# A change to a kernel

A Trainium2 kernel in Tile. Each change is traced through the code before it is run; then its result is given, and at the end why.

## The inputs

From the reference program:

~~~python
D_MODEL = 1024
BATCH = 1
SEQ = 512
DEPTH = 2
CHUNK = 64
N_A_LAYERS = DEPTH // 2
N_B_LAYERS = DEPTH - N_A_LAYERS
GMLP_BLOCK = 128
GMLP_WIDTH = D_MODEL
GMLP_GROUPS = 8
GMLP_GROUP_DIM = GMLP_WIDTH // GMLP_GROUPS
N_HEADS = 16
HEAD_DIM = D_MODEL // N_HEADS
LEFT_CHUNKS = 8
BAND = (LEFT_CHUNKS + 1) * CHUNK
PAD = LEFT_CHUNKS * CHUNK
REL_CLIP = 128
REL_SIZE = 2 * REL_CLIP + 1
D_FF = ((8 * D_MODEL // 3 + 127) // 128) * 128
CONV_WIDTH = 3
EPS = 1e-6
NEG_INF = -1e30
DEPTH_2 = 1
HEAD_DIM_2 = 64
FOX_HEADS = D_MODEL // 2 // HEAD_DIM_2
RWKV_HEADS = D_MODEL // 2 // HEAD_DIM_2
FOX_WIDTH = FOX_HEADS * HEAD_DIM_2
RWKV_WIDTH = RWKV_HEADS * HEAD_DIM_2
D_MIX = FOX_WIDTH + RWKV_WIDTH
Q_BLOCK = 128
RMS_EPS = 1e-6
LNX_EPS = 64e-5
DECAY_LORA = max(32, int(round(1.8 * D_MODEL ** 0.5 / 32)) * 32)
ICLR_LORA = max(32, int(round(1.8 * D_MODEL ** 0.5 / 32)) * 32)
GATE_LORA = max(32, int(round(0.6 * D_MODEL ** 0.8 / 32)) * 32)
FOX_COLS = sum(FOX_SPLITS)
def setup_inputs(seed=0):
    out = dict(first_inputs(seed))
    for name, value in second_inputs(seed + 1).items():
        if name != "x":
            out[name + "_2"] = value
    return out
def setup_inputs(seed=0):
    import zlib
    import numpy as np
    out = dict(_drawn_inputs(seed))
    spreads = {}
    factors = {'kv_norm_g': 3.061,
     'b_norm_g': 5.455,
     'norm1_g_2': 3.347,
     'fox_qn_g_2': 7.299,
     'fox_kn_g_2': 8.0,
     'fox_on_g_2': 18.885,
     'rw_decay_up_2': 8.0,
     'rw_a0_2': 3.077,
     'rw_iclr_up_2': 3.083,
     'rw_lnx_g_2': 21.804,
     'rw_lnx_b_2': 24.329,
     'final_g_2': 7.917,
     'norm2_g_2': 3.243}
    for name, (base, spread) in spreads.items():
        noise = np.random.default_rng([zlib.crc32(name.encode()), seed]).standard_normal(out[name].shape)
        drawn = base * np.exp(spread * noise) if base else spread * noise
        out[name] = __import__('jax').numpy.asarray(drawn.astype(out[name].dtype))
    for name, factor in factors.items():
        out[name] = (out[name] * factor).astype(out[name].dtype)
    return out
~~~

## The kernel

This version passes the check below. Parts that the changes do not touch are left out, as marked.

~~~python
from contextlib import ExitStack
import collections
import concourse.bass as bass
import concourse.tile as tile
from concourse import mybir
F32 = mybir.dt.float32
F32R = mybir.dt.float32r
BF16 = mybir.dt.bfloat16
I32 = mybir.dt.int32
AF = mybir.ActivationFunctionType
ALU = mybir.AluOpType
AX = mybir.AxisListType
PSUM = bass.MemoryType.PSUM
DRAM = bass.MemoryType.DRAM
S = 512
D = 1024
KD = D // 128
NT = S // 128
# ... lines 19 to 22 left out
        self.pools, self.n, self.all, self.i = (first, second), n, n + m, 0
    def tile(self, *a, **k):
        pool = self.pools[self.i % self.all >= self.n]
        self.i += 1
        return pool.tile(*a, **k)
class Builder:
# ... lines 29 to 35 left out
    def pool(self, **kw):
        if kw.get("space") is not DRAM:
            kw["reuse_waits"] = "tile"
        return self.tc.tile_pool(**kw)
# ... lines 40 to 43 left out
    def op(self, dt=F32R, name="op"):
        return self.ops.tile([128, S], dt, name=name, tag="op")
    def split(self, src, name="sp", pool=None):
        nc = self.nc
        pool = pool or self.ops
        hi, lo = (pool.tile([128, S], F32R, name=name + x, tag="op") for x in "hl")
        nc.scalar.copy(hi, src)
        nc.vector.tensor_sub(lo, src, hi)
        return hi, lo
# ... lines 53 to 58 left out
    def weights(self, w, k0, nk, c0, cn, gain=None, later=None):
        nc = self.nc
        raw = self.wp.tile([128, self.wsz], F32, name="wraw", tag="wraw", bufs=self.rawb)
# ... lines 62 to 84 left out
    def dense(self, w, krow0, xs, c0, cn, evac, gain=None, groups=None):
# ... lines 86 to 88 left out
        for gn in groups or [min(512, cn - g) for g in range(0, cn, 512)]:
# ... lines 90 to 94 left out
            for part in parts:
                for (k0, kn) in self.ksplit(nk, gn):
                    if k0 not in wts:
                        wts[k0] = self.weights(w, krow0 + k0, kn, c0 + g0, gn, gain)
                    wt = wts[k0]
                    for m in range(nm):
                        mc = min(128, gn - m * 128)
                        for k in range(kn):
# ... lines 103 to 105 left out
                            first, last = (k0 + k == 0), (k0 + k == nk - 1)
# ... lines 107 to 114 left out
    def dense_tok(self, w, xs, c0, evac, gain=None, early=None):
# ... lines 116 to 118 left out
        for (k0, kn) in self.ksplit(nk, 512):
            wt = early.pop(0) if early else self.weights(w, k0, kn, c0, 512, gain)
            for t in range(NT):
                tt = slice(t * 128, t * 128 + 128)
                for k in range(kn):
                    wh, wl = wt[k]
                    xh, xl = xs[k0 + k]
                    first, last = (k0 + k == 0), (k0 + k == nk - 1)
# ... lines 127 to 147 left out
        ps = self.ps.tile([128, S], F32, name="rs", tag="rs", bufs=1)
# ... lines 149 to 165 left out
    def residual2(self, m, ps, part=slice(0, S)):
# ... lines 167 to 183 left out
    def setup(self, keep):
# ... lines 185 to 193 left out
        rows = self.tmp.tile([128, 128], F32, name="rows0", tag="t")
# ... lines 195 to 248 left out
    def load_x(self):
# ... lines 250 to 263 left out
        for m in range(KD):
# ... lines 265 to 268 left out
            hi, lo, raw = parts[m]
# ... lines 270 to 272 left out
    def gmlp(self):
# ... lines 274 to 276 left out
        xs = self.xs0
# ... lines 278 to 333 left out
    def zeros(self):
        nc = self.nc
        self.xdr = self.dram.tile([8 * NT, 128, 2, 128], F32, name="xdr")
        self.racc = [self.dram.tile([S, D], F32, name=f"racc{i}") for i in range(2)]
# ... lines 338 to 345 left out
    def ffn(self, l):
# ... lines 347 to 351 left out
        xs = [self.split_scaled(self.hT[k], self.colt[:, self.cols["f_norm_g"][0] + 8 * l + k:][:, :1]) for k in range(KD)]
# ... lines 353 to 365 left out
        for h in range(2):
            acts = [None] * 11
            for m0, mn in ((0, 4), (4, 4), (8, 3)):
# ... lines 369 to 376 left out
                c0 = (h * 11 + m0) * 128
# ... lines 378 to 393 left out
    def rel_bias(self):
        nc, a = self.nc, self.a
        rb = self.t("rb")[:16, :257]
# ... lines 397 to 408 left out
    def rel_tile(self, m):
        nc, sk = self.nc, self.relsk
        pitch = 128 * 512 + 512
        T = self.relT[m % 2]
# ... lines 413 to 429 left out
    def attn_qko(self):
# ... lines 431 to 434 left out
        K, Q, T, PT, pO = {}, {}, {}, {}, {}
        side, late = collections.deque(), []
# ... lines 437 to 458 left out
        def ev_k(m, ps):
# ... lines 460 to 462 left out
            def part(j):
# ... lines 464 to 467 left out
        def ev_q(m, ps):
            q = self.t("q")
            nc.vector.scalar_tensor_tensor(q, ps, -0.125, rstd, op0=ALU.mult, op1=ALU.mult)
            Q[m] = [[self.misc.tile([128, S], F32R, name=f"q{n}{j}", tag=f"q{n}{j}", bufs=2) for n in "hl"] for j in range(2)]
            def part(j, x):
# ... lines 473 to 476 left out
        def weights(ws):
            raw = self.wp.tile([128, self.wsz], F32, name="wraw", tag="wraw", bufs=self.rawb)
# ... lines 479 to 481 left out
            def part(r, h, l, g):
# ... lines 483 to 497 left out
        def scores(m, i, js):
            W = (i + 1) * 128
# ... lines 500 to 507 left out
            P = self.t("P")[:, :n * W].rearrange("p (j w) -> p j w", j=n)
# ... lines 509 to 518 left out
        def transposed(m, i, js, P, st):
            W = (i + 1) * 128
# ... lines 521 to 590 left out
        units = [(m, i, js) for m in range(KD) for i in range(NT) for js in (((0, 1),) if i < 2 else ((0,), (1,)))]
        P = {}
# ... lines 593 to 654 left out
    def final_begin(self):
# ... lines 656 to 662 left out
        self.p1, self.p2 = (self.ps.tile([128, S], F32, name=n, tag=n, bufs=1) for n in ("rs", "rs2"))
        G = self.G1 = self.gains("norm1_g_2", 1)
        f, _ = self.cols["final_norm_g"]
        nc.vector.tensor_mul(G, G, self.colt[:, f:f + KD])
        self.xs, self.y1 = [], []
# ... lines 668 to 679 left out
    def final_x(self, part, y):
        nc = self.nc
        sh, G = self.mod[:, 0:KD], self.G1
        for k in range(KD):
            if len(self.xs) == k:
                self.xs.append([self.opsx.tile([128, S], F32R, name=n, tag="op") for n in ("nmh", "nml")])
# ... lines 686 to 694 left out
        for part, y in zip(self.HALVES, self.y1):
# ... lines 696 to 740 left out
    def head_sums(self, src, tag, bufs=2, n=S):
# ... lines 742 to 744 left out
    def mixed(self, i, ps, dst, n=128):
# ... lines 746 to 750 left out
    def zdense(self, cols, evac, w="w_in_2", xs=None):
        n = sum(c for _, c in cols)
        wt = self.wpiece(cols, w)
# ... lines 754 to 756 left out
    def wpiece(self, cols, w):
# ... lines 758 to 760 left out
        raw, hi, lo = (self.zw.tile([128, KD, 128], F32 if i == 0 else F32R, name=x, tag=x, bufs=2)
                       for i, x in enumerate(("zraw", "zhi", "zlo")))
        o = 0
        for c0, c in cols:
# ... lines 765 to 769 left out
    def zmm(self, ps, wt, n, xs, ks, first=True, last=True, part=slice(0, S)):
# ... lines 771 to 778 left out
        tag, bufs = self.mmtags[self.nmm % len(self.mmtags)]
        self.nmm += 1
        return self.ps.tile([128, S], F32, name="mm", tag=tag, bufs=bufs)
    def rwkv_lora(self, R):
# ... lines 783 to 792 left out
        def ev(ps):
            wa = R.tile([128, S], F32, name="wa", tag="k")
# ... lines 795 to 809 left out
    def rwkv_pair(self, m, R):
# ... lines 811 to 814 left out
        T = lambda n, b=1: R.tile([128, S], F32, name=n, tag=n, bufs=b)
# ... lines 816 to 854 left out
        at, bt, kt, kn = T("at"), T("bt"), T("kt"), T("kn")
# ... lines 856 to 883 left out
        last = nc.vector.tensor_mul(rk, hs, v)
# ... lines 885 to 926 left out
        self.P = z("P", [128, 128], 4)
    def rwkv_front(self, c, p, W, W2):
# ... lines 929 to 948 left out
        pz, px = mg[:, 0, :, :32], mg[:, 0, :, 32:]
# ... lines 950 to 953 left out
        pt = bank("pt", 3)
# ... lines 955 to 966 left out
        G = []
# ... lines 968 to 976 left out
        pz, px = mg[:, 1], mg[0:64, 2]
# ... lines 978 to 986 left out
    def rwkv_back(self, c, p, W2):
# ... lines 988 to 992 left out
        P = self.P[p]
# ... lines 994 to 999 left out
        R = W2.tile([128, 128], F32, name="R", tag="R", bufs=2)
# ... lines 1001 to 1014 left out
        py = bank("py", 1)[:, 0]
# ... lines 1016 to 1029 left out
    def rwkv_out(self, m, c0, c1):
# ... lines 1031 to 1034 left out
        T = lambda n, b=1: self.fox.tile([128, S], F32, name=n, tag=n, bufs=b)
        if n > 128:
            sv, d, sq, xe, y, n1 = (t[:, :n] for t in (T("zv", 2), T("zq", 2), T("zk", 2), T("xe"), T("y"), T("n1")))
        else:
            t1, t2 = T(("zv", "zq", "zk")[m % 3], 2), T(("xe", "y", "n1")[m % 3])
            sv, d, sq, xe, y, n1 = (t[:, i * n:(i + 1) * n] for t in (t1, t2) for i in range(3))
# ... lines 1041 to 1079 left out
        e, on, cu = (R.tile([128, S], F32, name=n, tag=n) for n in ("n1", "r", "v"))
# ... lines 1081 to 1095 left out
    def fox_z(self, m):
# ... lines 1097 to 1099 left out
        T = lambda n, b=1: self.fox.tile([128, S], F32, name=n, tag=n, bufs=b)
# ... lines 1101 to 1124 left out
    def fox_qkv(self, m):
# ... lines 1126 to 1128 left out
        T = lambda n, b=1: self.fox.tile([128, S], F32, name=n, tag=n, bufs=b)
# ... lines 1130 to 1152 left out
    def fox_att(self, m, W):
        self.mark(f"fox_att{m}")
        nc = self.nc
        T = lambda n, b=1: W.tile([128, S], F32, name=n, tag=n, bufs=b)
# ... lines 1157 to 1159 left out
        before = None
        for i, j in [(i, j) for i in range(NT) for j in range(2)] + [(None, None)]:
            if i is not None:
# ... lines 1163 to 1169 left out
                P = T("P", 2)
                nc.scalar.activation(P[:, :n], pS[:, :n], AF.Exp, bias=st[i][:, 0, j:j + 1], accum_out=st[i][:, 1, j:j + 1])
                yield 0.22 * (i + 1), 0.0
            if before:
# ... lines 1174 to 1179 left out
                PT = T("PT", 2)
# ... lines 1181 to 1199 left out
        pt = self.ps.tile([128, S], F32, name="foT", tag="fs", bufs=2)
# ... lines 1201 to 1208 left out
        live = list(range(len(streams)))
        after = {}
# ... lines 1211 to 1258 left out
        for c0, c1 in ((0, 3), (3, 4)):
# ... lines 1260 to 1262 left out
    def mix_begin(self):
        nc = self.nc
        wt = []
# ... lines 1266 to 1284 left out
    def mixing(self):
# ... lines 1286 to 1292 left out
        self.nsc = self.ndone = self.nfox = 0
        self.ys = [None] * 8
        self.ops = self.opsx
# ... lines 1296 to 1336 left out
        with ExitStack() as ms:
# ... lines 1338 to 1340 left out
            with self.pool(name="er2", bufs=self.NER2) as self.er2, self.pool(name="mp", bufs=1) as self.mp, self.pool(name="otmp", bufs=self.OT) as self.tmp:
# ... lines 1342 to 1351 left out
                self.xt = [[self.xp.tile([128, D], F32R, name=f"xt{t}{c}") for c in "hl"] for t in range(NT)]
# ... lines 1353 to 1401 left out
    ONES, PAIRS, FOURS = 16, 28, 16
    EARLY = [(e, i) for i in range(3) for e in range(4)]
    CAPS = ((0, 4, 64), (4, 8, 128), (8, 12, 96), (12, 20, 80), (20, 36, 64), (36, 48, 48), (48, 64, 32))
    def moe_consts(self):
        nc = self.nc
        M = self.mo
# ... lines 1408 to 1410 left out
        tr = M.tile([128, 128], F32, name="slot")
# ... lines 1412 to 1417 left out
        self.slot = tr
        iota(self.slot, [[1, 128]])
        self.slot1 = M.tile([128, 128], F32, name="slot1")
        nc.gpsimd.tensor_scalar(self.slot1, self.slot, 1.0, None, op0=ALU.add)
# ... lines 1422 to 1428 left out
        vals = self.vals = M.tile([128, NT, 64, 4], F32R, name="vals")
# ... lines 1430 to 1432 left out
        self.pos = M.tile([128, NT, 64], F32, name="pos")
        self.units = []
# ... lines 1435 to 1438 left out
        self.idx = M.tile([128, 64], I32, name="idx")
        self.wt = M.tile([128, nu], F32, name="wt")
        self.own = M.tile([128, 2, 4], F32, name="own")
# ... lines 1442 to 1467 left out
        G = self.gains("norm2_g_2", 4)
# ... lines 1469 to 1473 left out
        self.rb = self.mp.tile([128, 64], F32, name="rbias")
# ... lines 1475 to 1485 left out
    def moe_prep(self, lg):
        self.mark("moe_prep")
        nc, a = self.nc, self.a
        Q = self.mq
# ... lines 1490 to 1506 left out
        z, sc, sel = (Q.tile([128, NT, 64], F32, name=n) for n in ("z", "sc", "sel"))
        rr = Q.tile([128, NT, 65], F32R, name="rr")
        nc.gpsimd.tensor_scalar(rr, self.ones[:, None, :65].to_broadcast([128, NT, 65]), 0.0, None, op0=ALU.mult)
# ... lines 1510 to 1513 left out
        nc.vector.tensor_copy(rr[:, :, 0:33:32], rc[:, 4, :, None].to_broadcast([128, NT, 2]))
# ... lines 1515 to 1518 left out
        rms = Q.tile([128, S], F32R, name="rms")
        nc.scalar.copy(rms[:65], pr[:65])
        nc.vector.tensor_add(sel, sc, self.rb[:, None, :].to_broadcast([128, NT, 64]))
        m8 = Q.tile([128, NT, 8, 8], F32, name="m8", tag="m8")
        gs, g8, gm = (Q.tile([128, NT, 8], F32, name=n) for n in ("gs", "g8", "gm"))
# ... lines 1524 to 1536 left out
        nc.vector.tensor_add(s4(z), s4(sel), gm[:, :, :, None].to_broadcast([128, NT, 8, 8]))
# ... lines 1538 to 1544 left out
        maskb = Q.tile([128, NT, 64], BF16, name="maskb")
# ... lines 1546 to 1551 left out
        posu = Q.tile([128, NT, 64], F32, name="posu")
        nc.vector.scalar_tensor_tensor(posu, pp, 1.0, mask, op0=ALU.add, op1=ALU.mult)
        n = self.NSTAT
        oh = self.onehot(posu[:, :, 0:n], n, 64)
        self.oh = {0: oh}
# ... lines 1557 to 1561 left out
        key = Q.tile([64, 66], F32, name="key")
        nc.vector.tensor_copy(key[:, 65:66], pc[:64, 64:65])
        nc.vector.scalar_tensor_tensor(key[:, 0:65], pc[:64], 64.0, self.keyc[:64, 0], op0=ALU.mult, op1=ALU.subtract)
        rank = Q.tile([64, 1], F32, name="rank")
        perm = Q.tile([64, 64], F32, name="perm")
        nc.vector.tensor_scalar(perm, key[:, 0:64], key[:, 64:65], None, op0=ALU.is_gt)
        nc.vector.reduce_sum(rank, perm, axis=AX.X)
        nc.vector.tensor_scalar(perm, self.slot[:64, 0:64], rank, None, op0=ALU.is_equal)
        for t in range(NT):
            for h in range(2):
                c = slice(h * 512, (h + 1) * 512)
                ph = self.psg.tile([128, S], F32, name="ph", tag="px", bufs=2)
# ... lines 1574 to 1577 left out
                hi, lo = self.xt[t][0][:, c], self.xt[t][1][:, c]
# ... lines 1579 to 1587 left out
        ws = Q.tile([128, 2, NT], F32, name="ws")
        nc.vector.reduce_sum(ws[:, 0], wts, axis=AX.X)
        nc.vector.reciprocal(ws[:, 1], ws[:, 0])
        nc.vector.tensor_mul(wts, wts, ws[:, 1, :, None].to_broadcast([128, NT, 64]))
        nc.vector.tensor_scalar(wts, wts, 2.5, None, op0=ALU.mult)
        vals = self.vals
        nc.scalar.copy(vals[:, :, :n, 1], wts[:, :, :n])
        nc.vector.tensor_sub(vals[:, :, :n, 2], wts[:, :, :n], vals[:, :, :n, 1])
        self.early += [self.piece(*i) for i in self.EARLY[self.NER + self.NER2:]]
        early = dict(zip(self.EARLY, self.early))
        bank = lambda: self.ps.tile([128, S], F32, name="pd", tag="mm")
        hh = Q.tile([128, 2, 2, 128], F32, name="hh", tag="rms")
        mem = [(Q.tile([128, 256], F32, name="sg", tag=tag), hh[:, i], bank) for i, tag in enumerate(("m8", "sel"))]
        self.first = [dict(mem=mem[u], wt=self.wt[:, u:u + 1], whole=True, down=True, parts=[(0, 64), (64, 64)], c0=128 * u, raw=[[early[2 * u + e, i] for i in range(3)] for e in range(2)])
                      for u in range(n // 2)]
        self.xs = {0: []}
        def rows(h):
            self.xs[0].append(self.rows([(t, oh[:, t]) for t in range(NT)], h, True))
        def half(i, h):
            self.first[i]["xs"] = self.xs[0]
            self.gate_up_half(self.first[i], h)
        def turned(src):
# ... lines 1610 to 1613 left out
            nc.scalar.copy(r[:64], p[:64])
# ... lines 1615 to 1620 left out
        with self.tc.manual_schedule(engines={mybir.EngineType.PE}):
            rows(0)
            pe = self.ps.tile([128, 2, 64], F32, name="pe", tag="mm")
            for i, src in enumerate((self.pcol[:64], key[:, 65:66])):
                nc.tensor.matmul(pe[:, i], src.to_broadcast([64, 128]), perm, start=True, stop=True)
# ... lines 1626 to 1630 left out
            rows(1)
# ... lines 1632 to 1634 left out
            nc.vector.tensor_copy(self.pos, pm)
            self.slots(oh, vals[:, :, :n], n, 64, self.idx[:, :n], self.wt[:, :n // 2])
            self.gate_up(self.first[0])
            half(1, 1)
            self.hidden(self.first[0])
            pw = ordered(wT)
            nc.scalar.copy(vals[:, :, n:, 1], pw[:, :, n:])
            nc.vector.tensor_sub(vals[:, :, n:, 2], pw[:, :, n:], vals[:, :, n:, 1])
            self.gate_up(self.first[1])
            self.down(self.first[0])
            self.hidden(self.first[1])
            self.down(self.first[1])
    def overflow_list(self):
        nc = self.nc
        M = self.mx
# ... lines 1650 to 1658 left out
        nc.vector.tensor_tensor(f, cnt[:, None, :].to_broadcast([128, 4, 64]), thr, op=ALU.is_gt)
# ... lines 1660 to 1667 left out
        bc = lambda t: t[:, None, :].to_broadcast([128, 4, 64])
        for i, src in enumerate((bc(self.eid[:, 0]), bc(self.slot[:, 0:64]), thr)):
# ... lines 1670 to 1672 left out
    def overflow_rows(self):
        nc = self.nc
        pd = self.psg.tile([128, 3, 128], F32, name="pd", tag="px", bufs=2)
# ... lines 1676 to 1680 left out
    def overflow(self):
        self.mark("overflow")
        tc, nc = self.tc, self.nc
        M = self.mo
# ... lines 1685 to 1687 left out
        with tc.For_i(0, n, 1) as i:
# ... lines 1689 to 1691 left out
            nc.vector.tensor_scalar(p4, self.pos[:, :, bass.ds(r, 1)], self.ovoff[:, bass.ds(i, 1)], None, op0=ALU.subtract)
            v4 = M.tile([128, NT, 1, 4], F32R, name="ovvals")
            nc.vector.tensor_copy(v4, self.vals[:, :, bass.ds(r, 1), :])
            idx = M.tile([128, 1], I32, name="ovidx")
            wt = M.tile([128, 1], F32, name="ovwt")
            oh = self.onehot(p4, 1, 128)
            self.slots(oh, v4, 1, 128, idx, wt)
            job = dict(wt=wt, caps=[(0, 128, idx)], c0=0, parts=[(0, 128)], whole=True, down=True)
            job["raw"] = [[self.piece(bass.ds(e, 1), i) for i in range(3)]]
            job["xs"] = [self.rows([(t, oh[:, t, 0:128]) for t in range(NT)], h, True, self.big("ovx")) for h in range(2)]
            self.gate_up(job)
            self.hidden(job)
            self.down(job)
            num = M.tile([128, 1], F32, name="ovnum")
            nc.vector.tensor_copy(num, idx)
# ... lines 1707 to 1716 stand in the diff
    def slots(self, oh, vals, n, w, idx, wt, num=None):
        nc = self.nc
        u = 128 // w
        pt = self.psg.tile([128, 16, 4], F32, name="pt", tag="pt")
        for i in range(n):
            for t in range(NT):
                nc.tensor.matmul(pt[:w, i], oh[:, t, i * w:(i + 1) * w], vals[:, t, i], start=t == 0, stop=t == NT - 1)
        if u == 1:
            nc.vector.tensor_scalar(idx[:w], pt[:w, :n, 0], 1024.0, None, op0=ALU.add)
            sv = self.xp.tile([128, 2, 2], F32, name="svt", tag="svt", bufs=2)
            nc.vector.tensor_copy(sv[:, :n], pt[:, :n, 1:3])
            nc.vector.tensor_add(wt, sv[:, :n, 0], sv[:, :n, 1])
            return
        for i in range(2):
            for t in range(NT):
                nc.tensor.matmul(pt[:, 8 + u * i:8 + u * i + u], oh[:, t, i * 128:(i + 1) * 128], vals[:, t, u * i:u * i + u],
                                 start=t == 0, stop=t == NT - 1)
        nc.vector.tensor_scalar(idx[:w], pt[:w, :n, 0], 1024.0, None, op0=ALU.add)
        sv = self.xp.tile([128, 2, 4, 2], F32, name="svu", tag="svu", bufs=2)
        nc.vector.tensor_mul(sv[:, :, :u], pt[:, 8:8 + 2 * u, 1:3].rearrange("p (i j) c -> p i j c", i=2),
                             self.own[:, u // 4, None, :u, None].to_broadcast([128, 2, u, 2]))
        nc.vector.reduce_sum(wt, sv[:, :, :u], axis=AX.XY)
        if num is not None:
            nc.vector.tensor_mul(sv[:, :, :u, 0], pt[:, 8:8 + 2 * u, 0].rearrange("p (i j) -> p i j", i=2),
# ... lines 1741 to 1754 stand in the diff
        nc, a = self.nc, self.a
        eng = nc.sync
        if e is None:
            wg, wu, wd = (a[n][0] for n in ("sh_w_gate_2", "sh_w_up_2", "sh_w_down_2"))
            at = lambda w, s: w[s]
        else:
            wg, wu, wd = (a[n] for n in ("exp_w_gate_2", "exp_w_up_2", "exp_w_down_2"))
            at = (lambda w, s: w[0, e, s]) if isinstance(e, int) else (lambda w, s: w[0, e, s][0])
        if i < 2:
            raw = self.raw(pool)
            r = raw.rearrange("p (g k n) -> p k g n", g=2, k=4)
            for g, w in enumerate((wg, wu)):
                eng.dma_start(raw[:, g * 1024:g * 1024 + 1024], at(w, slice(i * 512, i * 512 + 512)).rearrange("(p k) n -> p (k n)", p=128))
        else:
            r = self.raw(pool).rearrange("p (k n) -> p k n", k=2)
            eng.dma_start(r, at(wd, slice(0, 256)).rearrange("(k p) n -> p k n", p=128))
        return r
    def wsplit(self, r, pool_lo=False):
        nc = self.nc
        hi = self.eh.tile([128, 512], F32R, name="eh", tag="eh")
        lo = self.eh.tile([128, 512], F32R, name="el", tag="el")
        nc.scalar.copy(hi, r)
# ... lines 1777 to 1781 left out
    def split_gu(self, job):
        job["gu"] = [[] for _ in job["raw"]]
        for k in range(KD):
            for gu, raw in zip(job["gu"], job["raw"]):
                gu.append(self.wsplit(raw[k // 4][:, k % 4]))
    def split_down(self, job):
        job["dn"] = [[] for _ in job["raw"]]
        for h in range(2):
            for k in range(2):
                for dn, raw in zip(job["dn"], job["raw"]):
                    dn.append(self.wsplit(raw[2][:, k, h * 512:h * 512 + 512]))
# ... lines 1793 to 1817 stand in the diff
        if h == 0:
            job["pg"] = self.psx.tile([128, 512], F32, name="pg", tag="pg")
# ... lines 1820 to 1825 stand in the diff
                    nc.tensor.matmul(job["pg"][b:b + n], x[:, c:c + n],
                                     job["raw"][j][h][:, k % 4] if whole else job["gu"][j][k][w],
                                     start=k == 0 and i == 0, stop=k == KD - 1 and (whole or i == 2))
    def gate_up(self, job):
        nc = self.nc
        if "pg" not in job:
            for h in range(2):
# ... lines 1833 to 1836 left out
        if job["wt"] is None:
            nc.vector.tensor_mul(sg, pg[:, 256:512], sg)
        else:
            nc.vector.scalar_tensor_tensor(sg, pg[:, 256:512], job["wt"], sg, op0=ALU.mult, op1=ALU.mult)
    def hidden(self, job):
# ... lines 1842 to 1846 left out
        if job["down"]:
            h = job["mem"][1] if "mem" in job else self.mj.tile([128, 2, 128], F32, name="hh", tag="hh", bufs=2)
            nc.scalar.copy(h, ph)
            job["h"] = [h]
        else:
            hh, hl = job["h"] = [self.mj.tile([128, 2, 128], F32R, name="h" + n, tag="h" + n, bufs=2) for n in "hl"]
            nc.scalar.copy(hh, ph)
            nc.vector.tensor_sub(hl, ph, hh)
    def down(self, job):
        nc = self.nc
        hs = job["h"]
        whole = job["down"]
        y = self.big("y")
        for h in range(2):
            c = slice(h * 512, h * 512 + 512)
            py = job["mem"][2]() if "mem" in job else self.psy.tile([128, 512], F32, name="py", tag="py")
            for k in range(2):
                for i, (x, w) in enumerate(((hs[0], None),) if whole else ((hs[0], 0), (hs[0], 1), (hs[1], 0))):
                    for j, (b, n) in enumerate(job["parts"]):
                        nc.tensor.matmul(py[b:b + n], x[:, k, b:b + n],
                                         job["raw"][j][2][:, k, c] if whole else job["dn"][j][2 * h + k][w],
                                         start=k == 0 and i == 0, stop=k == 1 and (whole or i == 2))
            nc.vector.tensor_mul(y[:, c], py, self.g2b[:, c])
        job["y"] = y
    def scatter(self, job, i, to=None):
        nc = self.nc
        if i < len(job["caps"]):
            to = self.racc[self.nsc % 2 if to is None else to]
            self.nsc += 1
            (b, n, idx), y = job["caps"][i], job["y"]
            nc.gpsimd.indirect_dma_start(out=to, out_offset=bass.IndirectOffsetOnAxis(ap=idx[:n], axis=0),
                                         in_=y[b:b + n], in_offset=None, bounds_check=S - 1, oob_is_err=False,
                                         compute_op=ALU.add)
    def moe(self):
        self.mark("moe")
        nc = self.nc
        self.idr = self.mx.tile([128, 384], F32R, name="idr")
        nc.vector.tensor_scalar(self.idr, self.ident[:, None, :].to_broadcast([128, 3, 128]), 0.0, None, op0=ALU.mult)
        nc.vector.tensor_copy(self.idr[:, 128:256], self.ident)
        caps = {r: c for a, b, c in self.CAPS for r in range(a, b)}
        why = "a permutation of the experts' numbers"
# ... lines 1888 to 1901 stand in the diff
            u = order[n]
            if isinstance(u, str):
                t = int(u[1])
                if t == 0:
                    self.shw = [[self.piece(None, i) for i in range(3)]]
                jobs[u] = dict(wt=None, caps=[(0, 128, self.tid[:, t:t + 1])], parts=[(0, 128)], c0=128 * (t % 2), raw=self.shw, whole=False, down=True)
                return
            rs = self.units[u]
            slots = [(128 // len(rs) * j, caps[r], self.idx[:, r:r + 1]) for j, r in enumerate(rs)]
# ... lines 1911 to 1919 stand in the diff
                e = nc.values_load(self.eidi[0:1, r:r + 1], engines=[mybir.EngineType.SP], min_val=0,
                                   max_val=self.NE - 1, skip_runtime_bounds_check_because=why)
                es.append(bass.ds(e, 1))
            raw = [[None] * 3 for _ in rs]
            whole = len(rs) > 1
# ... lines 1925 to 1937 stand in the diff
            u = order[n]
            if isinstance(u, str):
# ... lines 1940 to 1947 stand in the diff
        start(0)
        start(1)
        def unit(n, u):
            j = jobs[u]
            start(n + 2)
            j["xs"] = xs[n - n % 2]
            if u == "s0":
                self.split_gu(j)
            if isinstance(u, str):
                j["gu"] = jobs["s0"]["gu"]
            elif not j["whole"]:
                self.split_gu(j)
            late = n == len(order) - 1
            if n and not late:
                self.scatter(jobs[order[n - 1]], 0)
            if n == len(order) - 2:
# ... lines 1964 to 1966 left out
            if n % 2 == 0:
                slots(n + 2)
            gather(n - n % 2 + 2, n % 2, 0)
            if "mem" not in j:
                self.hidden(j)
            gather(n - n % 2 + 2, n % 2, 1)
            if not j["down"]:
# ... lines 1974 to 1980 stand in the diff
                self.overflow_list()
                self.fgr = self.big("fgr")[:KD, :128]
                nc.sync.dma_start(self.fgr, self.a["final_g_2"].rearrange("(k p) -> k p", p=128))
            if n == 10:
                self.overflow_rows()
                self.last_gain()
        with self.tc.manual_schedule(engines={mybir.EngineType.PE}):
            for n, u in enumerate(order):
                unit(n, u)
        j = jobs[order[-1]]
# ... lines 1991 to 1993 left out
        self.finish([(self.ysplit(jobs[order[-2 + i]]["y"]), self.hot[:, :, i * 128:(i + 1) * 128]) for i in range(2)],
                    [r[:, i * D:(i + 1) * D] for r in (self.raw() for _ in range(NT // 2)) for i in range(2)])
# ... lines 1996 to 2003 left out
    def last_begin(self):
        nc = self.nc
        self.fst = self.mj.tile([128, 4, NT], F32, name="fst")
        self.fgb = self.raw()[:, :D]
        for h in range(2):
            p = self.psg.tile([128, 4, 128], F32, name="pf", tag="px", bufs=2)
            for k in range(4):
# ... lines 2011 to 2018 stand in the diff
    def places(self, oh, num):
        for t in range(NT):
            self.nc.vector.tensor_scalar(oh[:, t], self.slot, 128.0 * t, num, op0=ALU.add, op1=ALU.is_equal)
    def ysplit(self, y):
        return [self.wsplit(y[:, 512 * h:512 * h + 512]) for h in range(2)]
    def finish(self, ys, more=None):
        nc, st = self.nc, self.fst
        banks = [(self.psg, "px"), (self.psx, "pg"), (self.psy, "py")]
        out = self.out.rearrange("b s d -> (b s) d")
# ... lines 2028 to 2034 stand in the diff
            po[t, h] = p = pool.tile([128, 512], F32, name="po", tag=tag, bufs=2)
            ops = [(oh, x) for y, oh in ys for x in y[h]]
            for i, (oh, x) in enumerate(ops):
                nc.tensor.matmul(p, oh[:, t], x, start=i == 0, stop=i == len(ops) - 1)
        def outputs(t):
            for h in range(2):
                s = self.sum[t][:, 512 * h:512 * h + 512]
                nc.vector.tensor_add(s, po[t, h], s)
        js = {}
        def other(t):
            if more:
                nc.vector.tensor_add(self.sum[t], more[t], self.sum[t])
            js[t] = self.big("jk")
            nc.scalar.activation(js[t], self.sum[t], AF.Square, accum_out=st[:, 0, t:t + 1])
        def norm(t):
            j = js[t]
            ms, rs, *t12 = (st[:, i, t:t + 1] for i in range(4))
            nc.vector.tensor_scalar(ms, ms, 1.0 / D, 1e-6, op0=ALU.mult, op1=ALU.add)
            self.newton_rsqrt(ms, rs, *t12)
            if t == self.POOLM:
                nc.scalar.mul(j, self.sum[t], rs)
                nc.gpsimd.tensor_mul(j, j, self.fgb)
            else:
                nc.vector.scalar_tensor_tensor(j, self.sum[t], rs, self.fgb, op0=ALU.mult, op1=ALU.mult)
            nc.sync.dma_start(out[rows[t]], j)
        for t in range(NT):
            for h in range(2):
                mm(t, h)
        for f, t in self.FIN:
# ... lines 2064 to 2070 stand in the diff
        es = ExitStack()
        pool = lambda **k: es.enter_context(self.pool(**k))
# ... lines 2073 to 2078 stand in the diff
        self.mixstack = ExitStack()
        self.opsx = self.mixstack.enter_context(self.pool(name="opsx", bufs=2 * KD, side=self.RIGHT))
        self.rstg = self.pool(name="rst", bufs=2, side=self.RIGHT)
        self.keep_rstd = self.rstg.__enter__()
        with self.pool(name="wp", bufs=2) as self.wp, self.pool(name="opsa", bufs=22) as self.opsa, self.pool(name="tmp", bufs=9) as self.tmp:
            self.ops = Ring(self.opsx, 2 * KD, self.opsa, 22)
            self.adag = self.pool(name="ada", bufs=1)
            self.ada = self.adag.__enter__()
            with self.pool(name="ps", bufs=5, space=PSUM) as self.ps:
                self.setup(keep)
                self.zeros()
                if only is None or "first" in only:
# ... lines 2091 to 2096 left out
            if only is None or "first" in only:
# ... lines 2098 to 2105 left out
            if only is None or "first" in only:
# ... lines 2107 to 2109 left out
            else:
# ... lines 2111 to 2118 left out
                for m in range(KD):
# ... lines 2120 to 2122 left out
                    for part in self.HALVES if m == KD - 1 else (slice(0, S),):
                        self.residual2(m, z, part)
# ... lines 2125 to 2133 left out
def kernel(**inputs):
# ... lines 2135 to 2139 left out
    for name in INS:
        v = np.ascontiguousarray(inputs[name])
        arrays["in_" + name] = v
        aps[name] = nc.dram_tensor("in_" + name, v.shape, mybir.dt.from_np(v.dtype), kind="ExternalInput").ap()
    out = nc.dram_tensor("out_0", (1, S, D), F32, kind="ExternalOutput").ap()
# ... lines 2145 to 2148 left out
~~~

## The check

Each version is built for the chip and then run in the instruction-level simulator with its race detector on. The run must end, and the outputs must be finite and agree with the reference within bounds. A version can fail by a data race, a semaphore race, a deadlock, NaN or inf, wrong values, a read of memory that it has not written, or a refusal by the build. The simulator fills memory that was never written with NaN and refuses most reads of bytes that still belong to an earlier tile. Tile gives a tile its slot at its first write; tiles of one tag take their slots in the order in which the code first writes them, while other ready work may be reordered; a deadlock over slots is found when the kernel is built. The race detector takes semaphore waits and drains, with what follows from them, as order. Queue order serves between TensorE's matmuls and transposes, except in the row-tile case below; on another engine it does not order a compute instruction's write after an earlier compute instruction's read, whatever the distance. It also counts as data races, when nothing orders them, two engines on one PSUM bank and 32-partition quadrant, reads included; two matmuls from different row tiles of one tiling mode into one bank and quadrant; and two Pool instructions in which different Q7 cores both read or both write the same 16 partitions, the cores being counted from each operand's start partition. A wait on an engine's compute instruction covers its earlier compute instructions. Most reads of SBUF or PSUM bytes last written under another tensor's name are refused, padding included.

## Change 1, to the kernel above

~~~diff
--- before.py
+++ after.py
@@ -1707,10 +1707,10 @@
             oh = self.xp.tile([128, NT, 256], F32R, name="oh", tag="oh", bufs=2)[:, :, :128]
             self.places(oh, num)
             self.finish([(self.ysplit(job["y"]), oh)])
-    def onehot(self, pos, n, w):
-        oh = self.xp.tile([128, NT, 256], F32R, name="oh", tag="oh", bufs=2)
+    def onehot(self, pos, n, w, oh=None, c0=0):
+        oh = self.xp.tile([128, NT, 256], F32R, name="oh", tag="oh", bufs=2) if oh is None else oh
         shape = [128, NT, n, w]
-        self.nc.vector.tensor_tensor(oh[:, :, :n * w].rearrange("p t (n w) -> p t n w", n=n),
+        self.nc.vector.tensor_tensor(oh[:, :, c0:c0 + n * w].rearrange("p t (n w) -> p t n w", n=n),
                                      pos[:, :, :, None].to_broadcast(shape),
                                      self.slot1[:, None, None, :w].to_broadcast(shape), op=ALU.is_equal)
         return oh
@@ -1741,14 +1741,45 @@
                                  self.own[:, u // 4, None, :u].to_broadcast([128, 2, u]))
             nc.vector.reduce_sum(num, sv[:, :, :u, 0], axis=AX.X)
             nc.vector.tensor_scalar(num, num, 1024.0, None, op0=ALU.add)
-    def batch_onehot(self, b):
-        rs = self.units[2 * b] + self.units[2 * b + 1]
-        self.oh[b] = self.onehot(self.pos[:, :, rs[0]:rs[-1] + 1], len(rs), 256 // len(rs))
-    def batch_slots(self, b, num=None):
-        rs = self.units[2 * b] + self.units[2 * b + 1]
-        n, r = len(rs), slice(rs[0], rs[-1] + 1)
-        u = slice(2 * b, 2 * b + 2)
-        self.slots(self.oh[b], self.vals[:, :, r], n, 256 // n, self.idx[:, r], self.wt[:, u], num)
+    def batch_onehot(self, us):
+        ra, rb = (self.units[u] for u in us)
+        if len(ra) == len(rb):
+            return self.onehot(self.pos[:, :, ra[0]:rb[-1] + 1], 2 * len(ra), 128 // len(ra))
+        oh = None
+        for i, r in enumerate((ra, rb)):
+            oh = self.onehot(self.pos[:, :, r[0]:r[-1] + 1], len(r), 128 // len(r), oh, 128 * i)
+        return oh
+    def batch_slots(self, us, oh, num=None):
+        ra, rb = (self.units[u] for u in us)
+        if len(ra) == len(rb):
+            r = slice(ra[0], rb[-1] + 1)
+            self.slots(oh, self.vals[:, :, r], 2 * len(ra), 128 // len(ra), self.idx[:, r], self.wt[:, us[0]:us[0] + 2], num)
+        else:
+            self.mixed_slots(us, oh)
+    def mixed_slots(self, us, oh):
+        nc = self.nc
+        pt = self.psg.tile([128, 16, 4], F32, name="pt", tag="pt")
+        for i, u in enumerate(us):
+            rs = self.units[u]
+            n, w, c, r = len(rs), 128 // len(rs), 128 * i, slice(rs[0], rs[-1] + 1)
+            vals = self.vals[:, :, r]
+            for j in range(n):
+                for t in range(NT):
+                    nc.tensor.matmul(pt[:w, 4 * i + j], oh[:, t, c + j * w:c + (j + 1) * w], vals[:, t, j], start=t == 0, stop=t == NT - 1)
+            if n > 1:
+                for t in range(NT):
+                    nc.tensor.matmul(pt[:, 8:8 + n], oh[:, t, c:c + 128], vals[:, t], start=t == 0, stop=t == NT - 1)
+        for i, u in enumerate(us):
+            rs = self.units[u]
+            n, w, r = len(rs), 128 // len(rs), slice(rs[0], rs[-1] + 1)
+            nc.vector.tensor_scalar(self.idx[:w, r], pt[:w, 4 * i:4 * i + n, 0], 1024.0, None, op0=ALU.add)
+            sv = self.xp.tile([128, 4, 2], F32, name="svm", tag="svu", bufs=2)
+            if n == 1:
+                nc.vector.tensor_copy(sv[:, 0], pt[:, 4 * i, 1:3])
+                nc.vector.tensor_add(self.wt[:, u:u + 1], sv[:, 0, 0:1], sv[:, 0, 1:2])
+            else:
+                nc.vector.tensor_mul(sv[:, :n], pt[:, 8:8 + n, 1:3], self.own[:, n // 4, :n, None].to_broadcast([128, n, 2]))
+                nc.vector.reduce_sum(self.wt[:, u:u + 1], sv[:, :n], axis=AX.XY)
     def raw(self, pool=None):
         return (pool or self.er).tile([128, 2048], F32, name="er", tag="er")
     def piece(self, e, i, pool=None):
@@ -1793,25 +1824,36 @@
     def rows(self, rhs, h, whole, to=None, x=None, qs=(0, 1)):
         nc = self.nc
         n = rhs[0][1].shape[-1]
+        mixed = whole not in (True, False)
         if x is None:
             x = [self.xp.tile([128, 4, 256], F32 if whole else F32R, name="xh", tag="xh", bufs=3) if to is None else
                  to.rearrange("p (k n) -> p k n", k=4)]
-            if not whole:
+            if mixed or not whole:
                 x.append(self.my.tile([128, 4, 256], F32R, name="xl", tag="xl", bufs=2))
+            if mixed:
+                xs = x.pop().rearrange("p k (i n) -> p i k n", i=2)
+                x = [x[0][:, :, :128], xs[:, 0], xs[:, 1]]
+        part, full = (slice(0, 128), slice(128, 256))[::1 if whole == "split first" else -1]
         for q in qs:
-            for i in range(len(x)):
+            for i in range(2 if mixed else len(x)):
                 px = self.psg.tile([128, 2, 256], F32, name="px", tag="px", bufs=2)
                 for f in range(2):
                     k = 4 * h + 2 * q + f
-                    ops = [(self.xt[t][p], oh) for t, oh in rhs for p in ((0, 1) if whole else (i,))]
+                    ops = [(self.xt[t][p], oh) for t, oh in rhs for p in ((0, 1) if whole is True else (i,))]
                     for j, (xt, oh) in enumerate(ops):
                         nc.tensor.matmul(px[:, f, :n], xt[:, k * 128:(k + 1) * 128], oh,
                                          start=j == 0, stop=j == len(ops) - 1)
-                dst = x[i][:, 2 * q:2 * q + 2, :n]
-                if i == 0:
-                    nc.scalar.copy(dst, px[:, :, :n])
+                dst = [d[:, 2 * q:2 * q + 2] for d in x]
+                if mixed and i == 0:
+                    nc.scalar.copy(dst[0], px[:, :, full])
+                    nc.scalar.copy(dst[1], px[:, :, part])
+                elif mixed:
+                    nc.vector.tensor_add(dst[0], px[:, :, full], dst[0])
+                    nc.vector.tensor_copy(dst[2], px[:, :, part])
+                elif i == 0:
+                    nc.scalar.copy(dst[0][:, :, :n], px[:, :, :n])
                 else:
-                    nc.vector.tensor_copy(dst, px[:, :, :n])
+                    nc.vector.tensor_copy(dst[1][:, :, :n], px[:, :, :n])
         return x
     def gate_up_half(self, job, h):
         nc = self.nc
@@ -1820,6 +1862,8 @@
         whole = job["whole"]
         for k in range(4 * h, 4 * h + 4):
             x = [x[:, k % 4] for x in job["xs"][h]]
+            if len(x) > 2:
+                x = x[:1] if whole else x[1:]
             for i, (x, w) in enumerate(((x[0], None),) if whole else ((x[0], 0), (x[0], 1), (x[1], 0))):
                 for j, (b, n) in enumerate(job["parts"]):
                     c = job["c0"] + b
@@ -1888,14 +1932,25 @@
         jobs = {}
         nu = len(self.units)
         n = self.NSTAT // 2
-        first = dict(T=0, S=n // 2, P=(n + self.ONES) // 2, Q=(n + self.ONES + self.PAIRS // 2) // 2)
-        order = []
-        for b in self.ORDER.split():
-            n = int(b[1:])
-            if b[0] == "H":
-                order += [f"s{2 * n}", f"s{2 * n + 1}"]
+        kinds = dict(T=0, S=n, P=n + self.ONES, Q=n + self.ONES + self.PAIRS // 2)
+        last = self.ORDER[-2:]
+        tail = [kinds[last[0]], kinds[last[0]] + 1]
+        kinds[last[0]] += 2
+        order, sh = [], 0
+        for c in self.ORDER.replace(" ", "")[:-2]:
+            if c == "H":
+                order.append(f"s{sh}")
+                sh += 1
             else:
-                order += [2 * (first[b[0]] + n), 2 * (first[b[0]] + n) + 1]
+                order.append(kinds[c])
+                kinds[c] += 1
+        order += tail
+        pairs = {n: order[n:n + 2] for n in range(0, len(order), 2)}
+        def kind(n):
+            if isinstance(order[n], str):
+                return None
+            wa, wb = (len(self.units[u]) > 1 for u in pairs[n])
+            return None if wa == wb else "whole first" if wa else "split first"
         def start(n):
             if n >= len(order):
                 return
@@ -1911,9 +1966,8 @@
             if n < self.NSTAT // 2:
                 jobs[u] = dict(self.first[n], caps=slots)
                 return
-            b = u // 2
-            if b not in self.oh:
-                self.batch_onehot(b)
+            if n % 2 == 0:
+                self.oh[n] = self.batch_onehot(pairs[n])
             w = 128 // len(rs)
             es = []
             for r in rs:
@@ -1925,13 +1979,13 @@
             for i in range(3):
                 for j, e in enumerate(es):
                     raw[j][i] = self.piece(e, i)
-            jobs[u] = dict(whole=whole, down=whole, wt=self.wt[:, u:u + 1], c0=128 * (u % 2), raw=raw,
+            jobs[u] = dict(whole=whole, down=whole, wt=self.wt[:, u:u + 1], c0=0 if kind(n - n % 2) else 128 * (n % 2), raw=raw,
                            parts=[(w * j, w) for j in range(len(rs))], caps=slots)
         def slots(n):
             if n < len(order) and not isinstance(order[n], str):
                 if n == len(order) - 2:
                     self.num = self.mj.tile([128, 2], F32, name="num")
-                self.batch_slots(order[n] // 2, self.num if n == len(order) - 2 else None)
+                self.batch_slots(pairs[n], self.oh[n], self.num if n == len(order) - 2 else None)
         def gather(n, h, q):
             if n >= len(order):
                 return
@@ -1940,8 +1994,8 @@
                 t = int(u[1])
                 rhs = [(t, self.idr[:, 128:384]), (t + 1, self.idr[:, 0:256])]
             else:
-                rhs = [(t, self.oh[u // 2][:, t]) for t in range(NT)]
-            x = self.rows(rhs, h, jobs[u]["whole"], x=xs[n][h] if q else None, qs=(q,))
+                rhs = [(t, self.oh[n][:, t]) for t in range(NT)]
+            x = self.rows(rhs, h, kind(n) or jobs[u]["whole"], x=xs[n][h] if q else None, qs=(q,))
             if q == 0:
                 xs[n] = xs.get(n, []) + [x]
         xs = self.xs
@@ -1974,7 +2028,7 @@
                 self.split_down(j)
             if n and not late:
                 for i in range(1, 4):
-                    self.scatter(jobs[order[n - 1]], i)
+                    self.scatter(jobs[order[n - 1]], i, self.lastacc if n == len(order) - 2 else None)
             if "mem" not in j:
                 self.down(j)
             if n == 8:
@@ -2011,8 +2065,9 @@
                 nc.tensor.matmul(p[:, k], self.fgc[:, 4 * h + k:4 * h + k + 1].to_broadcast([128, 128]), self.ident, start=True, stop=True)
             nc.scalar.copy(self.fgb[:, 512 * h:512 * h + 512], p)
         self.sum = [r[:, i * D:(i + 1) * D] for r in (self.raw() for _ in range(NT // 2)) for i in range(2)]
+        self.lastacc = 1 - self.nsc % 2
         for t in range(NT):
-            nc.sync.dma_start(self.sum[t], self.racc[self.nsc % 2][t * 128:(t + 1) * 128])
+            nc.sync.dma_start(self.sum[t], self.racc[1 - self.lastacc][t * 128:(t + 1) * 128])
         self.hot = self.xp.tile([128, NT, 256], F32R, name="oh", tag="oh", bufs=2)
         for i in range(2):
             self.places(self.hot[:, :, i * 128:(i + 1) * 128], self.num[:, i:i + 1])
@@ -2028,7 +2083,7 @@
         rows = [slice(t * 128, t * 128 + 128) for t in range(NT)]
         if more:
             for t in range(NT):
-                nc.sync.dma_start(more[t], self.racc[1 - self.nsc % 2][rows[t]])
+                nc.sync.dma_start(more[t], self.racc[self.lastacc][rows[t]])
         po = {}
         def mm(t, h):
             pool, tag = banks[(2 * t + h) % 3]
@@ -2064,7 +2119,7 @@
             dict(p=outputs, o=other, n=norm)[f](t)
     POOLM = 9
     FIN = [(c[0], int(c[1])) for c in "p0 p1 o0 p2 n0 o1 p3 n1 o2 n2 o3 n3".split()]
-    ORDER = "T0 Q0 S0 P0 S1 P1 S2 P2 S3 H0 Q1 H1 S4 P4 S5 P5 S6 P6 S7 P3"
+    ORDER = "TT SQ HH PP PP HH PP QS SS SS PP PP SS PP SQ SS SS SQ SS PP"
     def build(self, only=None):
         tc, nc = self.tc, self.nc
         self.RIGHT = "right"
@@ -2073,6 +2128,7 @@
         keep = pool(name="keep", bufs=1)
         self.small = pool(name="small", bufs=1)
         self.dram = pool(name="dram", bufs=1, space=DRAM)
+        pool(name="edge", bufs=1, side=self.RIGHT).tile([128, 40], F32, name="edge")
         self.hpg = self.pool(name="hp", bufs=1, side=self.RIGHT)
         self.hp = self.hpg.__enter__()
         self.hT = [t[:, i * S:(i + 1) * S] for t in (self.big(f"hT{m}") for m in range(KD // 2)) for i in range(2)]
~~~

### Trace

1. The hunks in order.
 - `onehot` gains `oh`, `c0`, writing columns `c0:c0+n*w` of a tag-"oh" tile.
 - `batch_onehot` and `batch_slots` take unit pairs. `mixed_slots` is new: PSUM tag "pt", SBUF tag "svu", writes to `self.idx` and `self.wt`.
 - `rows` gains a mixed mode over "px", "xh" and "xl". `gate_up_half` chooses among three operands.
 - `order`, `pairs` and `kind` replace `first`. `self.oh` is keyed by position, and `c0` goes by position.
 - `scatter`, `last_begin` and `finish` use `self.lastacc`.
 - `ORDER` is new, and a right-side pool "edge" holds a [128, 40] tile.

2. The order by hand. `self.first` holds two units and `n = self.NSTAT // 2` is 2, so NSTAT is 4. `kinds` starts at T=0, S=2, P=18, Q=18+14=32. `last` is "PP", `tail` is [18, 19], and P then starts at 20. The new string holds T 2, S 16, Q 4, H 4 and P 12 before the tail. S covers 2..17, Q 32..35, P 20..31 plus 18 and 19. That is 36 units and four shared jobs, 40 positions and 20 pairs. No unit is missed or repeated.

3. Are the equal pairs consecutive units, as the slice `ra[0]:rb[-1] + 1` needs? Each kind has one rising counter: the first SQ takes S=2, QS takes 3, the next SS takes 4 and 5. PP takes 20, 21 and so on. A Q shares its pair only with an S, so every equal pair is adjacent, and `self.wt[:, us[0]:us[0] + 2]` names its two columns.

4. Keys and definition before use. Position 0 uses the prepared `self.first` and `xs`. Unit 0 calls `start(2)`, which sets `self.oh[2]`, then `slots(2)` and `gather(2, 0, q)`; unit 1 does h=1. For HH, `start` returns before the one-hot and `gather` takes the `idr` branch. The last pair, n=38, is PP, so `num` reaches the old `slots` path. `kind` always receives an even n. These keys hold.

5. One-hot for the first SQ (units 2 and 32). The S writes columns 0:128 with n=1, w=128; the Q writes 128:256 with n=4, w=32. All 256 columns of all four t are written before `rhs = [(t, self.oh[n][:, t]) ...]` reads them. `overflow` keeps the defaults.

6. `mixed_slots` for that pair. S: `pt[:128, 0]`, four t, contraction 128. Q: `pt[:32, 4..7]`, then `pt[:, 8:12]` from `oh[:, t, 128:256]` and 16 columns of `vals`. Could a later start damage an earlier sum? On the PSUM page, the Trainium skill states that first_mm clears written bits over bank and quadrants but leaves data. Each group finishes its four t before the next begins, so no open sum is cut. For QS the Q uses 0..3 and 8..11 and the S uses 4: disjoint.

7. Its evacuation. `idx[:w, r]` takes `pt[:w, 4 * i:4 * i + n, 0]`, all written. S copies `pt[:, 4 * i, 1:3]` into `sv[:, 0]` and adds the two parts. Q multiplies [128, 4, 2] by `own[:, 1, :4, None]`, the index `own[:, u // 4]` picked for u=4, and reduces both dims to one column. The multiply has one PSUM operand. `sv` is 32 bytes in a 64-byte slot, and only written elements are read.

8. `rows` in mixed mode. "split first" gives part 0:128 and full 128:256; "whole first" swaps them, matching the order in the pair. For i=0 the high parts of `xt` go to `dst[0]` and `dst[1]`; for i=1 `tensor_add` adds the low parts into `dst[0]` and copies to `dst[2]`. So `dst[0]` is F32 high plus low, as the old whole path summed in PSUM, and the other two are the F32R pair. The shapes are [128, 2, 128] on both sides. The q=1 call passes the three-view list back, so k 2..3 are filled too.

9. Does `gate_up_half` read the right columns? With three views, whole takes `x[:1]` (F32 against raw F32) and split takes `x[1:]` (F32R). `c0` is 0 for both units because each view is 128 wide. The unused right half of "xh" is never read. The indexing agrees.

10. Slots of "xl": two buffers, one per half. Adjacent pairs that both use "xl" are SQ-HH, QS-SS-SS, and SQ-SS-SS-SQ-SS. In unit n, `gather(n + 2, 0, 0)` wants a third "xl" while unit n+1 still has to read the first. Under strictly fixed TensorE order both "px" buffers could fill and block. Does that decide it?

11. The old string has the same adjacency twice, S3-H0 and H1-S4, with the same tags, counts and call order in `unit`. It builds, so strict blocking cannot be the scheduler's full behaviour there. A new element is SS-SQ: the ScalarE copy into `dst[1]` also waits for "xl", so the first "px" buffer is held as well. What frees it is the same gate-up matmuls of unit n+1, which do not read the waiting pair. The manual scheduler's rule is not printed, so some doubt stays, without a demonstrated cycle.

12. Weights held by the shared jobs. Between HH and HH the old order had Q1, 24 pieces; now PP PP, 4 × 6 = 24. Neither uses `wsplit`, so the shared `gu` tiles meet no added "eh" pressure between them. `NER` and the `eh` depth are left out.

13. Accumulators. Before `last_begin`, `scatter(jobs[order[37]], 0)` raises `nsc` and has used `racc[1 - nsc % 2]`, which is `lastacc`. `sum` loads the other one and `more` loads `lastacc`. Position 37 is an S with one cap, so the calls with i=1..3 issue nothing. The argument still needs `lastacc` set; `last_begin`'s call line is left out, under the printed `if n == len(order) - 2:` most plausibly, which precedes it.

14. Pool "edge": 160 bytes per partition, never written or read. The total cannot be formed from what is printed.

15. Weighing: no wrong index, unwritten read or illegal operand was found. The riskiest new access is the mixed "xl"/"xh" use; `x = x[:1] if whole else x[1:]` closes its values, and the old S3-H0 adjacency supports its slots. A slot deadlock is the leading remaining risk, then space. The forecast is a pass.

Verdict before the run: it passes the check (chance of passing: 75 in 100).

### Result

The version deadlocked.

~~~text
DeadlockException: Deadlock detected!
Tile eh_18558 (needed by I-18560, InstTensorCopy from kernel.py::1807) is waiting for a slot of tag 'eh' (without tag= or offset=, a tile's tag is its name) of pool 'eh' (bufs=8); all of that tag's slots are held by eh_18465, eh_18469, eh_18473, eh_18477, eh_18542, eh_18546, eh_18550, eh_18554.
Tile xl_18413 (needed by I-18424, InstTensorCopy from kernel.py::1849) is waiting for a slot of tag 'xl' (without tag= or offset=, a tile's tag is its name) of pool 'my' (bufs=2); all of that tag's slots are held by xl_18056, xl_18221.
Tile px_18443 (needed by I-18444, InstMatmult from kernel.py::1844) is waiting for a slot of tag 'px' (without tag= or offset=, a tile's tag is its name) of pool 'psg' (bufs=2); all of that tag's slots are held by px_18414, px_18425.
Tile oh_18980 (needed by I-18981, InstTensorTensor from kernel.py::1713) is waiting for a slot of tag 'oh' (without tag= or offset=, a tile's tag is its name) of pool 'xp' (bufs=2); all of that tag's slots are held by oh_18302, oh_18691.
Tile er_18522 (needed by I-18523, InstDMACopy from kernel.py::1798) is waiting for a slot of tag 'er' (without tag= or offset=, a tile's tag is its name) of pool 'er' (bufs=9); all of that tag's slots are held by er_18152, er_18155, er_18308, er_18311, er_18314, er_18510, er_18513, er_18516, er_18519.
If the tiles on a line above must be live at the same time, raise bufs= for their tag or give some of them another tag.
  line 2201, in kernel: with tile.TileContext(nc, schedule_with_timeline_sim=True) as tc:
~~~

## Trying a fix

Step 11 saw both "px" buffers held but missed the cycle. With an SS pair before SQ, `xl_18056` and `xl_18221` stay in use until the second S runs `gate_up`. Meanwhile the first S gathers SQ. `nc.scalar.copy(dst[1], px[:, :, part])` (I-18424) waits for `xl_18413` and keeps `px_18414`; the low part for `dst[2]` keeps `px_18425`. The q=1 gather's first matmul, I-18444, needs `px_18443` and, in fixed TensorE order, stands before that `gate_up`. The "eh", "oh" and "er" lines follow from it. The change set this off by putting the high part into "xl"; the old path put it into "xh". A repair must empty the first "px" without "xl". The idle right half of "xh" does that, keeping `ORDER` and adding no buffer.

~~~diff
--- before.py
+++ after.py
@@ -1833,5 +1833,5 @@
             if mixed:
                 xs = x.pop().rearrange("p k (i n) -> p i k n", i=2)
-                x = [x[0][:, :, :128], xs[:, 0], xs[:, 1]]
+                x = [x[0][:, :, :128], xs[:, 0], xs[:, 1], x[0][:, :, 128:256]]
         part, full = (slice(0, 128), slice(128, 256))[::1 if whole == "split first" else -1]
         for q in qs:
@@ -1847,5 +1847,6 @@
                 if mixed and i == 0:
                     nc.scalar.copy(dst[0], px[:, :, full])
-                    nc.scalar.copy(dst[1], px[:, :, part])
+                    nc.scalar.copy(dst[3], px[:, :, part])
+                    nc.scalar.copy(dst[1], dst[3])
                 elif mixed:
                     nc.vector.tensor_add(dst[0], px[:, :, full], dst[0])
~~~

Each q now leaves only its low "px" waiting for "xl". The q=1 high part passes through the other slot, then the q=1 low part fills it, and `gate_up` of the second S can run. The staged copy holds no PSUM and keeps the gathered high values exactly. `x[1:]` gains an unread third view. No space is added. Faults behind the deadlock weigh most; a pass is likelier. Chance of passing: 72 in 100.

The patched version passed the check.

The run confirms that draining the first bank into the right half of "xh" breaks the cycle, and that in the simulator the values agree and no race is found; the patched version was not run on a chip. It cures the fault, keeps `ORDER` and every buffer count, and adds one ScalarE copy per q of each half in mixed pairs. The build now ends with the same slots for "eh", "oh" and "er", so those lines needed no cure of their own. The try's sentence that a repair must empty the first "px" without "xl" is too strong: another "xl" slot, where space allows it, would also end this wait.

## Why change 1 failed

The deciding rule is the code's own: `manual_schedule` fixes the TensorE order, so banks may wait for a held "xl" only if every gather matmul ahead of the `gate_up` that frees it can still find a "px" slot. The inside of `manual_schedule` and the line of `unit` that calls `gate_up` are not printed; the messages and the pass agree with this order. Before the change only the low banks waited for "xl", one per q, and two slots of "px" covered both. The mixed branch doubled that. The patch returns to one waiting bank per q.

On a chip. The build stops while the instructions are being ordered, so no program exists and nothing reaches a chip.

The trace in hindsight. Step 11 went wrong; step 10 had named the right sequence and the right question. Step 11 inferred from S3-H0 that "strict blocking cannot be the scheduler's full behaviour there". That pair is unmixed: only its two i=1 banks wait for "xl", so every gather matmul of the half can issue. Strict order is consistent with that pass.

Step 11 then noted that the mixed i=0 copy waits too, but took comfort in matmuls that "do not read the waiting pair". They need no such read: they stand behind `gather(n - n % 2 + 2, n % 2, 1)` in the PE order. Counting banks would have shown it: a mixed half needs four "px" tiles, all waiting on "xl", against `bufs=2`. Step 15's claim that S3-H0 supports the slots falls with it.

Step 10 was too broad in one point: after an SQ pair, unit n+1 is the Q, which takes only `x[:1]` and reads no "xl", so its wait does not arise at SQ-HH or SQ-SS.

To carry over. When a change makes the evacuation of a PSUM bank wait for a slot of another tag, count how many banks can wait on that tag at once against the slots that the banks have, and check whether the matmuls that free it come later in the fixed TensorE order. An older adjacency is evidence only if at least as many of its banks wait on that tag at the same point of the order.
